# A change to a kernel

A Trainium2 kernel in Tile. Each change is traced through the code before it is run; then its result is given, and at the end why.

## The inputs

From the reference program:

~~~python
D_MODEL = 2048
BATCH = 1
SEQ = 256
DEPTH = 2
N_MIXERS = 2
NORM_EPS = 1e-6
S5_GROUP = 16
S5_GROUPS = D_MODEL // S5_GROUP
S5_STATE = 64
S5_CHUNK = 1024
HEAD_DIM = 64
N_HEADS = D_MODEL // HEAD_DIM
KV_HEADS = N_HEADS // 8
GROUP = N_HEADS // KV_HEADS
Q_DIM = N_HEADS * HEAD_DIM
KV_DIM = KV_HEADS * HEAD_DIM
QKV_DIM = Q_DIM + 2 * KV_DIM
WINDOW = 128
ATTN_BLOCK = 128
D_FF = ((8 * D_MODEL // 3 + 255) // 256) * 256
kernel_name = "hybrid_s5_swa_sink_alibi_swiglu"
_drawn_inputs = setup_inputs
def setup_inputs(seed: int = 0) -> dict:
    key = jax.random.key(seed)
    ks = jax.random.split(key, 20)
    n_a = (DEPTH + 1) // 2
    n_b = DEPTH // 2
    nrm = jax.random.normal
    f32 = jnp.float32
    x = nrm(ks[0], (BATCH, SEQ, D_MODEL), f32)
    norm_mix = 1.0 + 0.02 * nrm(ks[1], (DEPTH, D_MODEL), f32)
    s5_a_re = -0.5 * jnp.exp(0.05 * nrm(ks[2], (n_a, S5_GROUPS, S5_STATE), f32))
    s5_a_im = math.pi * jnp.arange(S5_STATE, dtype=f32)[None, None, :] + 0.02 * nrm(ks[3], (n_a, S5_GROUPS, S5_STATE), f32)
    s5_log_step = jax.random.uniform(ks[4], (n_a, S5_GROUPS), f32, minval=math.log(1e-3), maxval=math.log(1e-1))
    s5_b_re = nrm(ks[5], (n_a, S5_GROUPS, S5_STATE, S5_GROUP), f32) * (2 * S5_GROUP) ** -0.5
    s5_b_im = nrm(ks[6], (n_a, S5_GROUPS, S5_STATE, S5_GROUP), f32) * (2 * S5_GROUP) ** -0.5
    s5_c_re = nrm(ks[7], (n_a, S5_GROUPS, S5_GROUP, S5_STATE), f32) * S5_STATE ** -0.5
    s5_c_im = nrm(ks[8], (n_a, S5_GROUPS, S5_GROUP, S5_STATE), f32) * S5_STATE ** -0.5
    s5_d = nrm(ks[9], (n_a, D_MODEL), f32)
    s5_w_glu = nrm(ks[10], (n_a, D_MODEL, 2 * D_MODEL), f32) * D_MODEL ** -0.5
    attn_w_qkv = nrm(ks[11], (n_b, D_MODEL, QKV_DIM), f32) * D_MODEL ** -0.5
    attn_b_qkv = 0.02 * nrm(ks[12], (n_b, QKV_DIM), f32)
    attn_sinks = 0.5 * nrm(ks[13], (n_b, N_HEADS), f32)
    attn_w_o = nrm(ks[14], (n_b, Q_DIM, D_MODEL), f32) * Q_DIM ** -0.5
    norm_ffn = 1.0 + 0.02 * nrm(ks[15], (DEPTH, D_MODEL), f32)
    ffn_w_gate = nrm(ks[16], (DEPTH, D_MODEL, D_FF), f32) * D_MODEL ** -0.5
    ffn_w_up = nrm(ks[17], (DEPTH, D_MODEL, D_FF), f32) * D_MODEL ** -0.5
    ffn_w_down = nrm(ks[18], (DEPTH, D_FF, D_MODEL), f32) * D_FF ** -0.5
    norm_final = 1.0 + 0.02 * nrm(ks[19], (D_MODEL,), f32)
    return {"x": x, "norm_mix": norm_mix, "s5_a_re": s5_a_re, "s5_a_im": s5_a_im,
            "s5_log_step": s5_log_step, "s5_b_re": s5_b_re, "s5_b_im": s5_b_im,
            "s5_c_re": s5_c_re, "s5_c_im": s5_c_im, "s5_d": s5_d, "s5_w_glu": s5_w_glu,
            "attn_w_qkv": attn_w_qkv, "attn_b_qkv": attn_b_qkv, "attn_sinks": attn_sinks,
            "attn_w_o": attn_w_o, "norm_ffn": norm_ffn, "ffn_w_gate": ffn_w_gate,
            "ffn_w_up": ffn_w_up, "ffn_w_down": ffn_w_down, "norm_final": norm_final}
def setup_inputs(seed=0):
    import zlib
    import numpy as np
    out = dict(_drawn_inputs(seed))
    spreads = {}
    factors = {'norm_mix': 4.409,
     's5_a_re': 8.0,
     'attn_b_qkv': 3.699,
     'norm_ffn': 2.814,
     'norm_final': 2.913}
    for name, (base, spread) in spreads.items():
        noise = np.random.default_rng([zlib.crc32(name.encode()), seed]).standard_normal(out[name].shape)
        drawn = base * np.exp(spread * noise) if base else spread * noise
        out[name] = __import__('jax').numpy.asarray(drawn.astype(out[name].dtype))
    for name, factor in factors.items():
        out[name] = (out[name] * factor).astype(out[name].dtype)
    return out
~~~

## The kernel

This version passes the check below. Parts that the changes do not touch are left out, as marked.

~~~python
from contextlib import ExitStack
import concourse.bass as bass
import concourse.tile as tile
from concourse import mybir
from concourse._compat import with_exitstack
from concourse.masks import make_identity
F32 = mybir.dt.float32
F32R = mybir.dt.float32r
I32 = mybir.dt.int32
AF = mybir.ActivationFunctionType
ALU = mybir.AluOpType
AX = mybir.AxisListType
PSUM = bass.MemoryType.PSUM
P = 128
D = 2048
T = 256
KT = D // P
NCH = D // 512
EPS = 1e-6
FF = 5632
FFC = FF // 512
FF_GROUPS = ((0, 1, 2), (3, 4, 5), (6, 7, 8), (9, 10))
G = 128
NS = 64
GC = 16
L = 4
NK = T // L
PAIRS = G // 2
HEADS = 32
HD = 64
WIN = 128
NEG = -1.0e30
MAGIC = 12582912.0
SIN_C = (-1.66666666e-01, 8.33333097e-03, -1.98408609e-04, 2.75252571e-06, -2.38889893e-08)
COS_C = (-0.5, 4.16666665e-02, -1.38888842e-03, 2.48010396e-05, -2.75246582e-07, 1.99073248e-09)
EXP_C = (1.0, 0.5, 0.16666415, 0.04166635, 0.00837516, 0.00139411)
def bc(ap, axis, n):
    v = ap.unsqueeze(axis)
    shape = list(v.shape)
    shape[axis] = n
    return v.to_broadcast(shape)
# ... lines 42 to 48 left out
):
    nc = tc.nc
    V, S, PL, PE = nc.vector, nc.scalar, nc.gpsimd, nc.tensor
    uid = [0]
    def nm(s):
        uid[0] += 1
        return f"{s}_{uid[0]}"
    x = x[0]
    out = out[0]
    cp = ctx.enter_context(tc.tile_pool(name="cp", bufs=1))
    pp = ctx.enter_context(tc.tile_pool(name="pp", bufs=4))
    def turned_tile(name):
        return pp.tile([P, 2, 4, T], F32R, tag="b8", name=nm(name))
    def normed_tile(name):
        return wp.tile([P, 2, 4, T], F32R, tag="xt", name=nm(name), bufs=4)
    class Weights:
        def __init__(self):
            self.src, self.raw, self.hl = [], [], []
            self.pools = []
            self.used = 0
        def add(self, ap):
            self.src.append(ap)
        def load(self, upto):
            while len(self.raw) < min(upto, len(self.src)):
                i = len(self.raw)
                t = pp.tile([P, 4, 512], F32, tag="raw", name=nm("raw"), bufs=2)
                nc.sync.dma_start(t, self.src[i].rearrange("(a p) n -> p a n", p=P))
                self.raw.append(t)
        def split(self, upto):
            while len(self.hl) < min(upto, len(self.src)):
                i = len(self.hl)
                self.load(i + 1)
                pool, n = self.pools[0]
                if len(self.pools) > 1:
                    at = i % sum(n for _, n in self.pools)
                    for pool, n in self.pools:
                        if at < n:
                            break
                        at -= n
                hi = pool.tile([P, 4, 512], F32R, tag="wh", name=nm("wh"), bufs=n)
                lo = pool.tile([P, 4, 512], F32R, tag="wl", name=nm("wl"), bufs=n)
                S.activation(hi, self.raw[i], AF.Copy)
                V.tensor_tensor(lo, self.raw[i], hi.bitcast(F32), op=ALU.subtract)
                self.hl.append((hi, lo))
        def next(self):
            i = self.used
            self.used += 1
            self.split(i + 3)
            self.load(i + 5)
            return self.hl[i]
    W = Weights()
# ... lines 100 to 103 left out
    def add_ffn(i):
        def gu(c):
            for w in (w_gate, w_up):
                for q in range(4):
                    W.add(w[i, 512 * q : 512 * (q + 1), 512 * c : 512 * (c + 1)])
        def down(g):
            for n in range(NCH):
                for c in FF_GROUPS[g]:
                    W.add(w_down[i, 512 * c : 512 * (c + 1), 512 * n : 512 * (n + 1)])
        ffn_order(gu, down)
    def ffn_order(gu, down):
        done = 0
        for g, chunks in enumerate(FF_GROUPS):
            for n, c in enumerate(chunks):
                gu(c)
                if n == 0 and g > 0:
                    down(g - 1)
        down(len(FF_GROUPS) - 1)
    add_ffn(0)
    for c in (4, 0, 1, 2, 3):
# ... lines 124 to 129 left out
    ident = cp.tile([P, P], F32, name="ident")
    make_identity(nc, ident)
    def s5():
        gt = []
        st = ExitStack()
        with st:
            sp = st.enter_context(tc.tile_pool(name="s5", bufs=1))
            ps = st.enter_context(tc.tile_pool(name="s5ps", bufs=8, space=PSUM))
            def big(shape, name):
                return sp.tile(shape, F32, tag="b8", name=nm(name), bufs=12)
            def lent(shape, name):
                return pp.tile(shape, F32, tag="b8", name=nm(name))
            def bank(shape, name="ps"):
                return ps.tile(shape, F32, tag="ps", name=nm(name))
            early = ExitStack()
            vst = ExitStack()
            vp = vst.enter_context(tc.tile_pool(name="s5v", bufs=1, side="right"))
            ep = early.enter_context(tc.tile_pool(name="s5early", bufs=1))
            are = ep.tile([G, NS], F32, name="are")
            aim = ep.tile([G, NS], F32, name="aim")
            ls = ep.tile([G, 1], F32, name="ls")
            gn = ep.tile([G, GC], F32, name="gn")
            nc.sync.dma_start(ls, log_step[0].unsqueeze(1))
            nc.scalar.dma_start(are, a_re[0])
            nc.sync.dma_start(aim, a_im[0])
            xv = x.rearrange("(k j) d -> k j d", j=L)
            xk = [big([NK, D], "xk") for _ in range(L)]
            Bn = lent([G, 2, NS, GC], "Bn")
            Cn = lent([G, GC, 2, NS], "Cn")
            nc.scalar.dma_start(gn, norm_mix[0].rearrange("(g c) -> g c", c=GC))
            nc.sync.dma_start(xk[0], xv[:, 0, :])
            nc.sync.dma_start(xk[1], xv[:, 1, :])
            nc.sync.dma_start(Bn[:, 0], b_re[0])
            nc.sync.dma_start(xk[2], xv[:, 2, :])
            nc.sync.dma_start(Bn[:, 1], b_im[0])
            nc.sync.dma_start(xk[3], xv[:, 3, :])
            drow = sp.tile([PAIRS, 32], F32, name="drow")
            grow_ = sp.tile([PAIRS, 32], F32, name="grow_")
            nc.sync.dma_start(drow, d_skip[0].rearrange("(a b) -> a b", b=32))
            nc.sync.dma_start(grow_, norm_mix[0].rearrange("(a b) -> a b", b=32))
            nc.sync.dma_start(Cn[:, :, 0], c_re[0])
            nc.sync.dma_start(Cn[:, :, 1], c_im[0])
            W.load(2)
            one = sp.tile([P, 1], F32, name="one")
            V.memset(one, 1.0)
            warm = sp.tile([P, 2], F32, name="warm")
            S.activation(warm[:, 0:1], one, AF.Sqrt)
            io = ep.tile([P, 1], I32, name="io")
            PL.iota(io, pattern=[[0, 1]], base=0, channel_multiplier=1)
            ib = ep.tile([P, 1], I32, name="ib")
            V.tensor_scalar(ib, io, 4, 1, ALU.logical_shift_right, ALU.bitwise_and)
            mask = sp.tile([P, 2], F32, name="mask")
            V.tensor_copy(mask[:, 1:2], ib)
            V.tensor_scalar(mask[:, 0:1], mask[:, 1:2], -1.0, 1.0, ALU.mult, ALU.add)
            sgn = sp.tile([P, 1], F32, name="sgn")
            V.memset(sgn[:NS], 1.0)
            V.memset(sgn[NS:], -1.0)
            def lay(nat, name, sign):
                o = big([P, G, GC], name)
                for c4 in range(0, GC, 4):
                    pt = bank([P, 4, G])
                    for c in range(4):
                        PE.transpose(pt[:, c], nat(c4 + c), ident)
                    S.activation(o[:, :, c4 : c4 + 4], pt.rearrange("p c g -> p g c"), AF.Copy, scale=sign)
                return o
            def swapped(a, name, s0, s1):
                o = big([P, G, GC], name)
                V.tensor_scalar(o[:NS], a[NS:], s0, None, ALU.mult)
                V.tensor_scalar(o[NS:], a[:NS], s1, None, ALU.mult)
                return o
            ssq = sp.tile([NK, L], F32, name="ssq")
            for j in range(L):
                junk = big([NK, D], "junk")
                S.activation(junk, xk[j], AF.Square, accum_out=ssq[:, j : j + 1])
            for ri in range(2):
                PL.tensor_tensor(Bn[:, ri], Bn[:, ri], bc(gn, 1, NS), op=ALU.mult)
            B1 = lay(lambda c: Bn.rearrange("p r s c -> p (r s) c")[:, :, c], "B1", 1.0)
            n_small = [0]
            def small(shape, dt=F32):
                n_small[0] += 1
                return ep.tile(shape, dt, name=f"sm{n_small[0]}")
            def exp(t, shape):
                a, n, r, p = small(shape), small(shape), small(shape), small(shape)
                V.tensor_scalar(a, t, -87.0, 88.0, ALU.max, ALU.min)
                V.tensor_scalar(n, a, 1.4426950408889634, MAGIC, ALU.mult, ALU.add)
                V.tensor_scalar(n, n, MAGIC, None, ALU.subtract)
                V.scalar_tensor_tensor(r, n, -0.693359375, a, ALU.mult, ALU.add)
                V.scalar_tensor_tensor(r, n, 2.12194440e-4, r, ALU.mult, ALU.add)
                V.tensor_scalar(p, r, EXP_C[-1], None, ALU.mult)
                for c in EXP_C[-2::-1]:
                    V.scalar_tensor_tensor(p, p, c, r, ALU.add, ALU.mult)
                e = small(shape, I32)
                V.tensor_scalar(e, n, 127.0, 8388608.0, ALU.add, ALU.mult)
                V.scalar_tensor_tensor(p, p, 1.0, e.bitcast(F32), ALU.add, ALU.mult)
# ... lines 224 to 245 left out
            LP = ep.tile([G, L, 2, NS], F32, name="LP")
# ... lines 247 to 249 left out
            def cmul(o, a, b, n):
                br = bc(b[:, 0, 0], 1, n)
                bi = bc(b[:, 0, 1], 1, n)
                t = ep.tile([G, L, NS], F32, tag="cm", name=nm("cm"), bufs=2)[:, :n]
                u = ep.tile([G, L, NS], F32, tag="cm", name=nm("cm"), bufs=2)[:, :n]
                V.tensor_tensor(o[:, :, 0], a[:, :, 0], br, op=ALU.mult)
                V.tensor_tensor(t, a[:, :, 1], bi, op=ALU.mult)
                V.tensor_tensor(o[:, :, 1], a[:, :, 1], br, op=ALU.mult)
                V.tensor_tensor(u, a[:, :, 0], bi, op=ALU.mult)
                V.tensor_tensor(o[:, :, 0], o[:, :, 0], t, op=ALU.subtract)
                V.tensor_tensor(o[:, :, 1], o[:, :, 1], u, op=ALU.add)
            r0 = rms_scale(sp, ssq, [NK, L])
            XQ = ep.tile([G, L, 2, NS], F32, name="XQ")
# ... lines 263 to 266 left out
            V.reciprocal(iv, den)
            V.tensor_scalar(nr, LP[:, 0, 0], -1.0, None, ALU.add)
            cmul(LP[:, 1:2], LP[:, 0:1], LP[:, 0:1], 1)
            V.tensor_tensor(u, LP[:, 0, 1], aim, op=ALU.mult)
# ... lines 271 to 278 left out
            cmul(XQ[:, 2::-1], LP[:, 0:3], XQ[:, 3:4], 3)
            B2 = swapped(B1, "B2", -1.0, 1.0)
            XQT = sp.tile([P, L, 2, G], F32, name="XQT")
            LPT = sp.tile([P, L, 2, G], F32, name="LPT")
            for src, dst in ((XQ, XQT), (LP, LPT)):
                two = ep.tile([G, L, 2, 2, NS], F32, tag="two", name=nm("two"), bufs=2)
                for hf in range(2):
                    v = src.rearrange("p l r s -> p (l r) s")[:, 4 * hf : 4 * hf + 4]
                    (S.copy if hf else V.tensor_copy)(
                        two.rearrange("p l r e s -> p (l r) e s")[:, 4 * hf : 4 * hf + 4], bc(v, 2, 2)
                    )
                for hf in range(2):
                    pt = bank([P, 2, 2, G])
                    for a in range(2):
                        for ri in range(2):
                            PE.transpose(pt[:, a, ri], two[:, 2 * hf + a, ri].rearrange("p e s -> p (e s)"), ident)
                    (S.copy if hf else V.tensor_copy)(dst[:, 2 * hf : 2 * hf + 2], pt)
            U = []
            def tokens(q):
                xs = big([NK, 16, L, 32], "xs")
                for j in range(L):
                    S.activation(
                        xs[:, :, j], xk[j][:, 512 * q : 512 * q + 512].rearrange("p (a b) -> p a b", b=32),
                        AF.Copy, scale=r0[:, j : j + 1],
                    )
                u = big([P, 16, 2, NK], "U")
                for b in range(2):
                    pu = bank([P, 8, NK])
                    for i in range(8):
                        PE.transpose(pu[:, i], xs[:, 8 * b + i].rearrange("p j b -> p (j b)"), ident[:NK, :NK])
                    S.activation(u[:, 8 * b : 8 * b + 8, 0], pu, AF.Copy, scale=mask[:, 0:1])
                    V.tensor_scalar(u[:, 8 * b : 8 * b + 8, 1], pu, mask[:, 1:2], None, ALU.mult)
                U.append(u)
            for q in range(2):
                tokens(q)
            drows = sp.tile([PAIRS, L, 32], F32, name="drows")
            PL.tensor_tensor(drow, drow, grow_, op=ALU.mult)
            PL.tensor_copy(drows, bc(drow, 1, L))
            cols = sp.tile([P, PAIRS], F32, name="cols")
            pc = bank([P, PAIRS])
            PE.transpose(pc, drows.rearrange("p j b -> p (j b)"), ident[:PAIRS, :PAIRS])
            V.tensor_copy(cols, pc)
            early.close()
            lp = st.enter_context(tc.tile_pool(name="s5late", bufs=1))
            Vt = [vp.tile([P, NK, 2, 32], F32, name=f"V{hf}") for hf in range(2)]
            X = []
            def turned_x(q, b):
                px = bank([P, 4, P], "px")
                for i in range(4):
                    PE.transpose(px[:, i], X[q][:, 4 * b + i].rearrange("p j b -> p (j b)"), ident)
                xt = lp.tile([P, 4, P], F32, tag="xt", name=nm("xt"), bufs=3)
                S.copy(xt, px)
                return xt
            def added(q, b, xt):
                pv = bank([P, 4, 2, NK], "pv")
                for i in range(4):
                    PE.matmul(pv[:, i], xt[:, i], U[q][:, 4 * b + i].rearrange("p g k -> p (g k)"),
                              start=True, stop=True)
                p0 = 16 * (q % 2) + 4 * b
                for g2 in range(2):
                    for ri in range(2):
                        (V.tensor_copy if g2 and ri else S.copy)(
                            Vt[q // 2][g2 * NS : (g2 + 1) * NS, :, ri, p0 : p0 + 4].rearrange("p k a -> p a k"),
                            pv[ri * NS : (ri + 1) * NS, :, g2],
                        )
            ahead = []
            for q in range(4):
                gs = slice(32 * q, 32 * q + 32)
                X.append(lent([P, 16, L, 32], "X"))
                tmp = big([P, 16, L, 32], "tmp")
                for o, ri, b, eng in ((tmp, 1, B2, PL), (X[q], 0, B1, V)):
                    for j in range(L):
                        eng.tensor_tensor(
                            o[:, :, j].rearrange("p a (g c) -> p a g c", g=2),
                            bc(XQT[:, j, ri, gs].rearrange("p (a g) -> p a g", g=2), 3, GC),
                            b[:, gs].rearrange("p (a g) c -> p a g c", g=2), op=ALU.mult,
                        )
                V.tensor_tensor(X[q], X[q], tmp, op=ALU.add)
                if q == 0:
                    tokens(2)
                    tokens(3)
                if q == 1:
                    C1 = lay(lambda c: Cn[:, c].rearrange("p r s -> p (r s)"), "C1", sgn)
                for b in range(4):
                    ahead.append((q, b, turned_x(q, b)))
                    if len(ahead) > 1:
                        added(*ahead.pop(0))
            added(*ahead.pop(0))
            C2 = swapped(C1, "C2", 1.0, -1.0)
            WS = sp.tile([P, 2, 2, 2, 32], F32, name="WS")
            for g2 in range(2):
                pr = slice(g2 * NS, (g2 + 1) * NS)
                for ri in range(2):
                    V.tensor_copy(WS[pr, 0, ri], LPT[pr, 3, 0, g2::2].rearrange("p (h a) -> p h a", h=2))
                V.tensor_copy(WS[pr, 1, 0], LPT[pr, 3, 1, g2::2].rearrange("p (h a) -> p h a", h=2))
                V.tensor_scalar(
                    WS[pr, 1, 1], LPT[pr, 3, 1, g2::2].rearrange("p (h a) -> p h a", h=2), -1.0, None, ALU.mult
                )
            tc.keep_in_program_order(S.activation(warm[:, 1:2], one, AF.Gelu_apprx_tanh))
            KO = lp.tile([P, PAIRS, GC], F32, name="KO")
            for q in range(4):
                pk = bank([P, 16, 32], "pk")
                for i in range(16):
                    PE.matmul(
                        pk[:, i], X[q][:, i].rearrange("p j b -> p (j b)"),
                        C1[:, 32 * q + 2 * i : 32 * q + 2 * i + 2, :], start=True, stop=True,
                    )
                ko = KO[:, 16 * q : 16 * q + 16]
                k1 = lp.tile([P, 16, GC], F32, tag="k1", name=nm("k1"), bufs=2)
                S.activation(ko, pk[:, :, 0:GC], AF.Copy, scale=mask[:, 0:1])
                S.activation(k1, pk[:, :, GC : 2 * GC], AF.Copy, scale=mask[:, 1:2])
                PL.tensor_tensor(ko, ko, k1, op=ALU.add)
            idm = lp.tile([P, GC], F32, name="idm")
            PL.tensor_tensor(idm, ident[:, 96:112], ident[:, 112:128], op=ALU.add)
            dd = big([P, PAIRS, GC], "dd")
            r3 = slice(96, 128)
            PL.tensor_tensor(dd[r3], bc(cols[r3], 2, GC), bc(idm[r3], 1, PAIRS), op=ALU.mult)
            PL.tensor_tensor(KO[r3], KO[r3], dd[r3], op=ALU.add)
            M = []
            for hf in range(2):
                m = lent([P, 32, L, GC], "M")
                PL.memset(m, 0.0)
                for j in range(L):
                    for jj in range(j, L):
                        s_ = 3 - (jj - j)
                        S.copy(
                            m[32 * j : 32 * j + 32, :, jj, :],
                            KO[32 * s_ : 32 * s_ + 32, 32 * hf : 32 * hf + 32],
                        )
                M.append(m)
            py = []
            for m in range(8):
                py.append(bank([P, 4, 2, L * GC], "py"))
                for h in range(2):
                    for i in range(4):
                        pair = 8 * m + 4 * h + i
                        for g2 in range(2):
                            PE.matmul(
                                py[m][h * NK : (h + 1) * NK, i, g2], U[pair // 16][:, pair % 16, g2],
                                M[pair // 32][:, pair % 32].rearrange("p a b -> p (a b)"),
                                start=i == 0 and g2 == 0, stop=False,
                            )
            Tt = []
            for q in range(4):
                gs = slice(32 * q, 32 * q + 32)
                t_ = big([P, 32, L, GC], "T")
                tmp = big([P, 32, L, GC], "tmpT")
                lr = LPT[:, :, 0, gs].rearrange("p l g -> p g l")
                li = LPT[:, :, 1, gs].rearrange("p l g -> p g l")
                PL.tensor_tensor(t_, bc(C1[:, gs], 2, L), bc(lr, 3, GC), op=ALU.mult)
                PL.tensor_tensor(tmp, bc(C2[:, gs], 2, L), bc(li, 3, GC), op=ALU.mult)
                PL.tensor_tensor(t_, t_, tmp, op=ALU.add)
                Tt.append(t_)
            St = [None] * 4
            for k in range(NK):
                if k:
                    for hf in range(2):
                        a = Vt[hf][:, k - 1]
                        v = Vt[hf][:, k]
                        t_ = lp.tile([P, 2, 2, 32], F32, tag="sc", name=nm("sc"), bufs=4)
# ... lines 439 to 441 left out
                if k in (31, 47, 57, 63):
                    k0 = {31: 0, 47: 32, 57: 48, 63: 58}[k]
                    k1 = min(k, NK - 2) + 1
                    for q in range(4):
                        if k == 31:
                            St[q] = big([P, 16, 2, NK], "S")
                            PL.memset(St[q][:, :, :, 0:1], 0.0)
                        for g2 in range(2):
                            for ri in range(2):
                                eng = V.tensor_copy if k == 63 and ri else S.copy
                                eng(
                                    St[q][ri * NS : (ri + 1) * NS, :, g2, k0 + 1 : k1 + 1],
                                    Vt[q // 2][
                                        g2 * NS : (g2 + 1) * NS, k0:k1, ri, 16 * (q % 2) : 16 * (q % 2) + 16
                                    ].rearrange("p k a -> p a k"),
                                )
            vst.close()
            W.pools.append((ctx.enter_context(tc.tile_pool(name="w0", bufs=1, side="right")), 2))
            W.split(2)
            def turned(m, y):
                pt = bank([P, L, 2, NK], "pt")
                for j in range(L):
                    PE.transpose(pt[:, j], y[:, j].rearrange("p g c -> p (g c)"), ident)
                if m % 2 == 0:
                    gt.append(turned_tile("gt"))
                a0 = 2 * (m % 2)
                hi = gt[-1][:, 0, a0 : a0 + 2].rearrange("p h (k j) -> p h k j", j=L)
                lo = gt[-1][:, 1, a0 : a0 + 2].rearrange("p h (k j) -> p h k j", j=L)
                for h in range(2):
                    v = pt[:, :, h].rearrange("p j k -> p k j")
                    S.copy(hi[:, h], v)
                    V.tensor_tensor(lo[:, h], v, hi[:, h].bitcast(F32), op=ALU.subtract)
            last = None
            for m in range(8):
                for h in range(2):
                    for i in range(4):
                        pair = 8 * m + 4 * h + i
                        q, pq = pair // 16, pair % 16
                        for g2 in range(2):
                            PE.matmul(
                                py[m][h * NK : (h + 1) * NK, i, g2], St[q][:, pq, g2],
                                Tt[q][:, 2 * pq + g2].rearrange("p a b -> p (a b)"),
                                start=False, stop=i == 3 and g2 == 1,
                            )
                y = lp.tile([P, L, 8, GC], F32, tag="y", name=nm("y"), bufs=3)
                S.activation(
                    y.rearrange("p j g c -> p g j c"), py[m].rearrange("p a b (j c) -> p (a b) j c", j=L),
                    AF.Gelu_apprx_tanh,
                )
                if last:
                    turned(*last)
                last = (m, y)
            turned(*last)
        return gt
    def rms_scale(pool, ssq, shape):
        v = pool.tile(shape, F32, tag="rv", name=nm("rv"), bufs=2)
        s = pool.tile(shape, F32, tag="rs", name=nm("rs"), bufs=2)
        y = pool.tile(shape, F32, tag="ry", name=nm("ry"), bufs=2)
        t = pool.tile(shape, F32, tag="rt", name=nm("rt"), bufs=2)
        V.tensor_scalar(v, ssq, 1.0 / D, EPS, ALU.mult, ALU.add)
        S.activation(s, v, AF.Sqrt)
        V.reciprocal(y, s)
        V.tensor_tensor(t, y, y, op=ALU.mult)
        V.scalar_tensor_tensor(t, t, -0.5, v, ALU.mult, ALU.mult)
        V.scalar_tensor_tensor(y, t, 1.5, y, ALU.add, ALU.mult)
        return y
    left = []
    def linear(xt, n_pieces=None):
        n_pieces = n_pieces or len(xt)
        acc = [pacc.tile([P, 512], F32, tag="acc", name=nm("acc")) for _ in range(2)]
# ... lines 512 to 526 left out
    def normed(n, g):
        o = normed_tile("xT")
        for a in range(4):
            kt = 4 * n + a
            pt = ptr.tile([P, 2, P], F32, tag="tr", name=nm("tr"))
            for t in range(2):
                PE.transpose(pt[:, t], h[t][:, kt * P : (kt + 1) * P], ident)
            v = pt.rearrange("p t c -> p (t c)")
            gc = gcol[:, g, kt : kt + 1]
            S.activation(o[:, 0, a], v, AF.Copy, scale=gc)
            V.scalar_tensor_tensor(o[:, 1, a], v, gc, o[:, 0, a].bitcast(F32), ALU.mult, ALU.subtract)
        return o
    class Norm:
        def __init__(self, g):
            self.g = g
            self.ssq = wp.tile([P, 2, NCH], F32, tag="ssq", name=nm("ssq"), bufs=2)
            self.xt = [None] * NCH
        def chunk(self, n):
            for t in range(2):
                junk = wp.tile([P, 512], F32, tag="junk", name=nm("junk"), bufs=2)
                S.activation(
                    junk, h[t][:, 512 * n : 512 * n + 512], AF.Square, accum_out=self.ssq[:, t, n : n + 1]
                )
            if self.g is not None:
                left.append(lambda: self.xt.__setitem__(n, normed(n, self.g)))
        def scale(self):
            s = wp.tile([P, 2], F32, tag="ss", name=nm("ss"), bufs=2)
            V.tensor_reduce(s, self.ssq, AX.X, ALU.add)
            return rms_scale(wp, s, [P, 2])
    def tmp2(name, bufs=4):
        return wp.tile([P, 512], F32, tag=name, name=nm(name), bufs=bufs)
    def glu(norm):
        for c in range(NCH):
            pa = linear(gt)
            pb = linear(gt)
            for t in range(2):
                hc = h[t][:, 512 * c : 512 * c + 512]
                sg = tmp2("act")
                S.activation(sg, pb[t], AF.Sigmoid)
                V.tensor_tensor(sg, pa[t], sg, op=ALU.mult)
                V.tensor_tensor(hc, hc, sg, op=ALU.add)
            norm.chunk(c)
    def swiglu(norm, out_norm):
        ht = {}
        r = [None]
        def turned(c, hm):
            o = turned_tile("hT")
            for t in range(2):
                pt = ptr.tile([P, 4, P], F32, tag="tr", name=nm("tr"))
                for a in range(4):
                    PE.transpose(pt[:, a], hm[t][:, a * P : (a + 1) * P], ident)
                ts_ = slice(t * P, (t + 1) * P)
                S.copy(o[:, 0, :, ts_], pt)
                V.tensor_tensor(o[:, 1, :, ts_], pt, o[:, 0, :, ts_].bitcast(F32), op=ALU.subtract)
            ht[c] = o
# ... lines 582 to 594 left out
        def down(g):
            xt = Later(ht, FF_GROUPS[g])
            for n in range(NCH):
                acc = linear(xt, len(FF_GROUPS[g]))
                for t in range(2):
                    hc = h[t][:, 512 * n : 512 * n + 512]
                    V.tensor_tensor(hc, hc, acc[t], op=ALU.add)
                if g == len(FF_GROUPS) - 1:
                    out_norm.chunk(n)
        ffn_order(gu, down)
    class Later:
        def __init__(self, d, keys):
            self.d, self.keys = d, keys
        def __getitem__(self, i):
            return self.d[self.keys[i]]
    def attention(norm, out_norm):
        with tc.tile_pool(name="at", bufs=1) as ap:
            ji = ap.tile([P, 384], I32, name="ji")
            PL.iota(ji[:, 0:128], pattern=[[1, 128]], base=0, channel_multiplier=-1)
            PL.iota(ji[:, 128:384], pattern=[[1, 256]], base=-WIN, channel_multiplier=-1)
            nd = ap.tile([P, 384], F32, name="nd")
# ... lines 616 to 622 left out
            sk = ap.tile([P, HEADS], F32, name="sk")
            nc.gpsimd.dma_start(sk, sinks[0].unsqueeze(0).to_broadcast([P, HEADS]))
            def bias(c):
                b = ap.tile([P, 512], F32, tag="bias", name=nm("bias"), bufs=2)
                nc.gpsimd.dma_start(b, b_qkv[0, 512 * c : 512 * c + 512].unsqueeze(0).to_broadcast([P, 512]))
                return b
            acc = linear(norm.xt)
            r = norm.scale()
            r8 = ap.tile([P, 2], F32, name="r8")
            V.tensor_scalar(r8, r, HD ** -0.5, None, ALU.mult)
            b = bias(4)
            kv = ap.tile([P, 2, 512], F32, name="kv")
            for t in range(2):
                V.scalar_tensor_tensor(kv[:, t], acc[t], r[:, t : t + 1], b, ALU.mult, ALU.add)
            kT = ap.tile([P, 4, 2, P], F32, name="kT")
            def turn_k():
                for t in range(2):
                    pt = ptr.tile([HD, 4, P], F32, tag="tr", name=nm("tr"))
                    for c in range(4):
                        PE.transpose(pt[:, c], kv[:, t, HD * c : HD * c + HD], ident)
                    S.copy(kT[:HD, :, t], pt)
                    V.tensor_copy(kT[HD:, :, t], pt)
            left.append(turn_k)
            ot = []
            def heads(c, q):
                st = {}
                def turn_q():
                    st["qT"] = ap.tile([P, 4, 2, P], F32, tag="qT", name=nm("qT"), bufs=2)
                    for t in range(2):
                        pt = ptr.tile([P, 4, P], F32, tag="tr", name=nm("tr"))
                        for a in range(4):
                            PE.transpose(pt[:, a], q[:, t, a * P : (a + 1) * P], ident)
                        (S.copy if t else V.tensor_copy)(st["qT"][:, :, t], pt)
                    ot.append(turned_tile("oT"))
                def scores(g4):
                    s = ap.tile([P, 4, 384], F32, tag="sc", name=nm("sc"), bufs=2)
                    mx = ap.tile([P, 4, 2], F32, tag="mx", name=nm("mx"), bufs=2)
                    for i in range(4):
# ... lines 661 to 663 left out
                        sp_ = pat.tile([P, 384], F32, tag="at", name=nm("at"))
# ... lines 665 to 674 left out
                    es = ap.tile([P, 4, 2], F32, tag="es", name=nm("es"), bufs=2)
                    V.tensor_tensor(es, mx, skb, op=ALU.add)
                    S.activation(es, es, AF.Exp)
                    sm = ap.tile([P, 4, 2], F32, tag="sm", name=nm("sm"), bufs=2)
# ... lines 679 to 688 left out
                def values(g4):
                    s = st[g4]
                    for pr in range(2):
                        po = pat.tile([P, 2, P], F32, tag="at", name=nm("po"))
                        for e in range(2):
                            i = 2 * pr + e
                            pt = ptr.tile([P, 3, P], F32, tag="tr", name=nm("tr"))
                            for b3 in range(3):
                                PE.transpose(pt[:, b3], s[:, i, b3 * P : (b3 + 1) * P], ident)
                            pT = ap.tile([P, 3, P], F32, tag="pT", name=nm("pT"), bufs=3)
# ... lines 699 to 709 left out
            for c in range(4):
# ... lines 711 to 713 left out
                q = ap.tile([P, 2, 512], F32, tag="q", name=nm("q"), bufs=2)
# ... lines 715 to 724 left out
    wp = ctx.enter_context(tc.tile_pool(name="wp", bufs=1))
    pacc = ctx.enter_context(tc.tile_pool(name="pacc", bufs=4, space=PSUM))
    ptr = ctx.enter_context(tc.tile_pool(name="ptr", bufs=2, space=PSUM))
    pat = ctx.enter_context(tc.tile_pool(name="pat", bufs=2, space=PSUM))
    W.pools.append((wp, 1))
    h = [wp.tile([P, D], F32, name=f"h{t}") for t in range(2)]
    for t in range(2):
        nc.scalar.dma_start(h[t], x[t * P : (t + 1) * P, :])
    grow = wp.tile([3 * KT, P], F32, name="grow")
    for i, v in enumerate((norm_ffn[0], norm_mix[1], norm_ffn[1])):
        nc.scalar.dma_start(grow[i * KT : (i + 1) * KT], v.rearrange("(a p) -> a p", p=P))
    gcol = wp.tile([P, 3, KT], F32, name="gcol")
    pg_ = ptr.tile([P, 3 * KT], F32, tag="tr", name=nm("tr"))
    PE.transpose(pg_, grow, ident[: 3 * KT, : 3 * KT])
    V.tensor_copy(gcol.rearrange("p a b -> p (a b)"), pg_)
    def dump():
        for t in range(2):
            nc.sync.dma_start(out[t * P : (t + 1) * P, :], h[t])
    n0 = Norm(0)
    glu(n0)
    if stage == "h1":
        left.clear()
        return dump()
    n1 = Norm(1)
    swiglu(n0, n1)
    if stage == "h2":
        left.clear()
        return dump()
    n2 = Norm(2)
    attention(n1, n2)
# ... lines 755 to 760 left out
    nf = pp.tile([P, D], F32, tag="b8", name="nf")
# ... lines 762 to 765 left out
_INS = ["x", "norm_mix", "s5_a_re", "s5_a_im", "s5_log_step", "s5_b_re", "s5_b_im", "s5_c_re", "s5_c_im",
        "s5_d", "s5_w_glu", "attn_w_qkv", "attn_b_qkv", "attn_sinks", "attn_w_o", "norm_ffn",
        "ffn_w_gate", "ffn_w_up", "ffn_w_down", "norm_final"]
_OUTS = [((1, 256, 2048), "float32")]
def kernel(**inputs):
# ... lines 771 to 777 left out
    for name in _INS:
        a = _np.ascontiguousarray(inputs[name])
        arrays[f"in_{name}_dram"] = a
        args.append(nc.dram_tensor(f"in_{name}_dram", a.shape, _mybir.dt.from_np(a.dtype), kind="ExternalInput").ap())
    for i, (shape, dtype) in enumerate(_OUTS):
        dt = _mybir.dt.from_np(_np.dtype(dtype))
        args.append(nc.dram_tensor(f"out_{i}_dram", shape, dt, kind="ExternalOutput").ap())
# ... lines 785 to 789 left out
~~~

## The check

Each version is built for the chip and then run in the instruction-level simulator with its race detector on. The run must end, and the outputs must be finite and agree with the reference within bounds. A version can fail by a data race, a semaphore race, a deadlock, NaN or inf, wrong values, a read of memory that it has not written, or a refusal by the build. The simulator fills memory that was never written with NaN and refuses most reads of bytes that still belong to an earlier tile. Tile gives a tile its slot at its first write; tiles of one tag take their slots in the order in which the code first writes them, while other ready work may be reordered; a deadlock over slots is found when the kernel is built.

## Change 1, to the kernel above

~~~diff
--- before.py
+++ after.py
@@ -129,6 +129,7 @@
     add_ffn(1)
     ident = cp.tile([P, P], F32, name="ident")
     make_identity(nc, ident)
+    gcol = cp.tile([P, 3, KT], F32, name="gcol")
     def s5():
         gt = []
         st = ExitStack()
@@ -153,16 +154,19 @@
             nc.scalar.dma_start(are, a_re[0])
             nc.sync.dma_start(aim, a_im[0])
             xv = x.rearrange("(k j) d -> k j d", j=L)
-            xk = [big([NK, D], "xk") for _ in range(L)]
+            xk = [big([P, D // 2], "xk") for _ in range(L)]
+            def load_x(j):
+                for ph in range(2):
+                    nc.sync.dma_start(xk[j][ph * NK : (ph + 1) * NK], xv[:, j, ph * (D // 2) : (ph + 1) * (D // 2)])
             Bn = lent([G, 2, NS, GC], "Bn")
             Cn = lent([G, GC, 2, NS], "Cn")
             nc.scalar.dma_start(gn, norm_mix[0].rearrange("(g c) -> g c", c=GC))
-            nc.sync.dma_start(xk[0], xv[:, 0, :])
-            nc.sync.dma_start(xk[1], xv[:, 1, :])
+            load_x(0)
+            load_x(1)
             nc.sync.dma_start(Bn[:, 0], b_re[0])
-            nc.sync.dma_start(xk[2], xv[:, 2, :])
+            load_x(2)
             nc.sync.dma_start(Bn[:, 1], b_im[0])
-            nc.sync.dma_start(xk[3], xv[:, 3, :])
+            load_x(3)
             drow = sp.tile([PAIRS, 32], F32, name="drow")
             grow_ = sp.tile([PAIRS, 32], F32, name="grow_")
             nc.sync.dma_start(drow, d_skip[0].rearrange("(a b) -> a b", b=32))
@@ -197,13 +201,24 @@
                 V.tensor_scalar(o[:NS], a[NS:], s0, None, ALU.mult)
                 V.tensor_scalar(o[NS:], a[:NS], s1, None, ALU.mult)
                 return o
-            ssq = sp.tile([NK, L], F32, name="ssq")
+            ssq = sp.tile([P, L], F32, name="ssq")
             for j in range(L):
-                junk = big([NK, D], "junk")
+                junk = big([P, D // 2], "junk")
                 S.activation(junk, xk[j], AF.Square, accum_out=ssq[:, j : j + 1])
+            both = sp.tile([P, 2, NK], F32, name="both")
+            for ph in range(2):
+                PL.tensor_tensor(both[:, ph], ident[:, :NK], ident[:, NK:], op=ALU.add)
+            pss = bank([P, L])
+            PE.matmul(pss, both.rearrange("p a b -> p (a b)"), ssq, start=True, stop=True)
             for ri in range(2):
                 PL.tensor_tensor(Bn[:, ri], Bn[:, ri], bc(gn, 1, NS), op=ALU.mult)
             B1 = lay(lambda c: Bn.rearrange("p r s c -> p (r s) c")[:, :, c], "B1", 1.0)
+            grow = ep.tile([3 * KT, P], F32, name="grow")
+            for i, v in enumerate((norm_ffn[0], norm_mix[1], norm_ffn[1])):
+                nc.scalar.dma_start(grow[i * KT : (i + 1) * KT], v.rearrange("(a p) -> a p", p=P))
+            pg = bank([P, 3 * KT])
+            PE.transpose(pg, grow, ident[: 3 * KT, : 3 * KT])
+            S.copy(gcol.rearrange("p a b -> p (a b)"), pg)
             n_small = [0]
             def small(shape, dt=F32):
                 n_small[0] += 1
@@ -258,7 +273,7 @@
                 V.tensor_tensor(u, a[:, :, 0], bi, op=ALU.mult)
                 V.tensor_tensor(o[:, :, 0], o[:, :, 0], t, op=ALU.subtract)
                 V.tensor_tensor(o[:, :, 1], o[:, :, 1], u, op=ALU.add)
-            r0 = rms_scale(sp, ssq, [NK, L])
+            r0 = rms_scale(sp, pss, [P, L])
             XQ = ep.tile([G, L, 2, NS], F32, name="XQ")
             nr, den, iv, u, w = (small(sh) for _ in range(5))
             V.tensor_tensor(den, are, are, op=ALU.mult)
@@ -293,31 +308,30 @@
                         for ri in range(2):
                             PE.transpose(pt[:, a, ri], two[:, 2 * hf + a, ri].rearrange("p e s -> p (e s)"), ident)
                     (S.copy if hf else V.tensor_copy)(dst[:, 2 * hf : 2 * hf + 2], pt)
-            U = []
-            def tokens(q):
-                xs = big([NK, 16, L, 32], "xs")
-                for j in range(L):
-                    S.activation(
-                        xs[:, :, j], xk[j][:, 512 * q : 512 * q + 512].rearrange("p (a b) -> p a b", b=32),
-                        AF.Copy, scale=r0[:, j : j + 1],
-                    )
-                u = big([P, 16, 2, NK], "U")
+            U, xs = [], []
+            def tokens(t):
+                if t % 2 == 0:
+                    xs.append(big([P, 16, L, 32], "xs"))
+                    for j in range(L):
+                        S.activation(
+                            xs[-1][:, :, j],
+                            xk[j][:, 256 * t : 256 * t + 512].rearrange("p (a b) -> p a b", b=32),
+                            AF.Copy, scale=r0[:, j : j + 1],
+                        )
+                u = big([P, 2, 8, 2, NK], "U")
                 for b in range(2):
-                    pu = bank([P, 8, NK])
-                    for i in range(8):
-                        PE.transpose(pu[:, i], xs[:, 8 * b + i].rearrange("p j b -> p (j b)"), ident[:NK, :NK])
-                    S.activation(u[:, 8 * b : 8 * b + 8, 0], pu, AF.Copy, scale=mask[:, 0:1])
-                    V.tensor_scalar(u[:, 8 * b : 8 * b + 8, 1], pu, mask[:, 1:2], None, ALU.mult)
-                U.append(u)
-            for q in range(2):
-                tokens(q)
-            drows = sp.tile([PAIRS, L, 32], F32, name="drows")
-            PL.tensor_tensor(drow, drow, grow_, op=ALU.mult)
-            PL.tensor_copy(drows, bc(drow, 1, L))
-            cols = sp.tile([P, PAIRS], F32, name="cols")
-            pc = bank([P, PAIRS])
-            PE.transpose(pc, drows.rearrange("p j b -> p (j b)"), ident[:PAIRS, :PAIRS])
-            V.tensor_copy(cols, pc)
+                    pu = bank([P, 4, 2, NK])
+                    for i in range(4):
+                        PE.transpose(
+                            pu[:, i], xs[-1][:, 8 * (t % 2) + 4 * b + i].rearrange("p j b -> p (j b)"), ident
+                        )
+                    v = pu.rearrange("p a h k -> p h a k")
+                    S.activation(u[:, :, 4 * b : 4 * b + 4, 0], v, AF.Copy, scale=mask[:, 0:1])
+                    V.tensor_scalar(u[:, :, 4 * b : 4 * b + 4, 1], v, mask[:, 1:2], None, ALU.mult)
+                U.append(u.rearrange("p h a g k -> p (h a) g k"))
+            def at(pair):
+                return pair % 32 // 8, pair // 32 * 8 + pair % 8
+            tokens(0)
             early.close()
             lp = st.enter_context(tc.tile_pool(name="s5late", bufs=1))
             Vt = [vp.tile([P, NK, 2, 32], F32, name=f"V{hf}") for hf in range(2)]
@@ -329,42 +343,46 @@
                 xt = lp.tile([P, 4, P], F32, tag="xt", name=nm("xt"), bufs=3)
                 S.copy(xt, px)
                 return xt
-            def added(q, b, xt):
+            def added(t, b, xt):
                 pv = bank([P, 4, 2, NK], "pv")
                 for i in range(4):
-                    PE.matmul(pv[:, i], xt[:, i], U[q][:, 4 * b + i].rearrange("p g k -> p (g k)"),
+                    PE.matmul(pv[:, i], xt[:, i], U[t][:, 4 * b + i].rearrange("p g k -> p (g k)"),
                               start=True, stop=True)
-                p0 = 16 * (q % 2) + 4 * b
+                p0 = 8 * t + 4 * (b % 2)
                 for g2 in range(2):
                     for ri in range(2):
                         (V.tensor_copy if g2 and ri else S.copy)(
-                            Vt[q // 2][g2 * NS : (g2 + 1) * NS, :, ri, p0 : p0 + 4].rearrange("p k a -> p a k"),
+                            Vt[b // 2][g2 * NS : (g2 + 1) * NS, :, ri, p0 : p0 + 4].rearrange("p k a -> p a k"),
                             pv[ri * NS : (ri + 1) * NS, :, g2],
                         )
+            def split_groups(ap, t):
+                v = ap.rearrange("p (h g) -> p h g", h=2) if len(ap.shape) == 2 else ap.rearrange(
+                    "p (h g) c -> p h g c", h=2)
+                return v[:, :, 16 * t : 16 * t + 16]
             ahead = []
-            for q in range(4):
-                gs = slice(32 * q, 32 * q + 32)
+            for t in range(4):
                 X.append(lent([P, 16, L, 32], "X"))
                 tmp = big([P, 16, L, 32], "tmp")
-                for o, ri, b, eng in ((tmp, 1, B2, PL), (X[q], 0, B1, V)):
+                for o, ri, b, eng in ((tmp, 1, B2, PL), (X[t], 0, B1, V)):
                     for j in range(L):
                         eng.tensor_tensor(
-                            o[:, :, j].rearrange("p a (g c) -> p a g c", g=2),
-                            bc(XQT[:, j, ri, gs].rearrange("p (a g) -> p a g", g=2), 3, GC),
-                            b[:, gs].rearrange("p (a g) c -> p a g c", g=2), op=ALU.mult,
+                            o[:, :, j].rearrange("p (h a) (g c) -> p h a g c", g=2, h=2),
+                            bc(split_groups(XQT[:, j, ri], t).rearrange("p h (a g) -> p h a g", g=2), 4, GC),
+                            split_groups(b, t).rearrange("p h (a g) c -> p h a g c", g=2), op=ALU.mult,
                         )
-                V.tensor_tensor(X[q], X[q], tmp, op=ALU.add)
-                if q == 0:
-                    tokens(2)
-                    tokens(3)
-                if q == 1:
+                V.tensor_tensor(X[t], X[t], tmp, op=ALU.add)
+                if t < 3:
+                    tokens(t + 1)
+                if t == 1:
                     C1 = lay(lambda c: Cn[:, c].rearrange("p r s -> p (r s)"), "C1", sgn)
                 for b in range(4):
-                    ahead.append((q, b, turned_x(q, b)))
+                    ahead.append((t, b, turned_x(t, b)))
                     if len(ahead) > 1:
                         added(*ahead.pop(0))
             added(*ahead.pop(0))
-            C2 = swapped(C1, "C2", 1.0, -1.0)
+            C2 = big([P, G, GC], "C2")
+            S.copy(C2[:NS], C1[NS:])
+            S.mul(C2[NS:], C1[:NS], -1.0)
             WS = sp.tile([P, 2, 2, 2, 32], F32, name="WS")
             for g2 in range(2):
                 pr = slice(g2 * NS, (g2 + 1) * NS)
@@ -375,35 +393,43 @@
                     WS[pr, 1, 1], LPT[pr, 3, 1, g2::2].rearrange("p (h a) -> p h a", h=2), -1.0, None, ALU.mult
                 )
             tc.keep_in_program_order(S.activation(warm[:, 1:2], one, AF.Gelu_apprx_tanh))
-            KO = lp.tile([P, PAIRS, GC], F32, name="KO")
-            for q in range(4):
+            drows = sp.tile([PAIRS, L, 32], F32, name="drows")
+            PL.tensor_tensor(drow, drow, grow_, op=ALU.mult)
+            PL.tensor_copy(drows, bc(drow, 1, L))
+            cols = sp.tile([P, PAIRS], F32, name="cols")
+            pc = bank([P, PAIRS])
+            PE.transpose(pc, drows.rearrange("p j b -> p (j b)"), ident[:PAIRS, :PAIRS])
+            V.tensor_copy(cols, pc)
+            KO = lp.tile([P, 4, 16, GC], F32, name="KO")
+            idm = lp.tile([P, GC], F32, name="idm")
+            PL.tensor_tensor(idm, ident[:, 96:112], ident[:, 112:128], op=ALU.add)
+            r3 = slice(96, 128)
+            for t in range(4):
                 pk = bank([P, 16, 32], "pk")
                 for i in range(16):
-                    PE.matmul(
-                        pk[:, i], X[q][:, i].rearrange("p j b -> p (j b)"),
-                        C1[:, 32 * q + 2 * i : 32 * q + 2 * i + 2, :], start=True, stop=True,
-                    )
-                ko = KO[:, 16 * q : 16 * q + 16]
+                    g0 = 2 * (32 * (i // 8) + 8 * t + i % 8)
+                    PE.matmul(pk[:, i], X[t][:, i].rearrange("p j b -> p (j b)"), C1[:, g0 : g0 + 2, :],
+                              start=True, stop=True)
                 k1 = lp.tile([P, 16, GC], F32, tag="k1", name=nm("k1"), bufs=2)
-                S.activation(ko, pk[:, :, 0:GC], AF.Copy, scale=mask[:, 0:1])
+                S.activation(KO[:, t], pk[:, :, 0:GC], AF.Copy, scale=mask[:, 0:1])
                 S.activation(k1, pk[:, :, GC : 2 * GC], AF.Copy, scale=mask[:, 1:2])
-                PL.tensor_tensor(ko, ko, k1, op=ALU.add)
-            idm = lp.tile([P, GC], F32, name="idm")
-            PL.tensor_tensor(idm, ident[:, 96:112], ident[:, 112:128], op=ALU.add)
-            dd = big([P, PAIRS, GC], "dd")
-            r3 = slice(96, 128)
-            PL.tensor_tensor(dd[r3], bc(cols[r3], 2, GC), bc(idm[r3], 1, PAIRS), op=ALU.mult)
-            PL.tensor_tensor(KO[r3], KO[r3], dd[r3], op=ALU.add)
+                PL.tensor_tensor(KO[:, t], KO[:, t], k1, op=ALU.add)
+                dd = lp.tile([P, 2, 8, GC], F32, tag="dd", name=nm("dd"), bufs=2)
+                PL.tensor_tensor(
+                    dd[r3], bc(cols.rearrange("p (h a) -> p h a", h=2)[r3, :, 8 * t : 8 * t + 8], 3, GC),
+                    bc(bc(idm[r3], 1, 8), 1, 2), op=ALU.mult,
+                )
+                PL.tensor_tensor(KO[r3, t], KO[r3, t], dd[r3].rearrange("p h a c -> p (h a) c"), op=ALU.add)
             M = []
             for hf in range(2):
-                m = lent([P, 32, L, GC], "M")
+                m = lent([P, 2, 16, L, GC], "M")
                 PL.memset(m, 0.0)
                 for j in range(L):
                     for jj in range(j, L):
                         s_ = 3 - (jj - j)
                         S.copy(
-                            m[32 * j : 32 * j + 32, :, jj, :],
-                            KO[32 * s_ : 32 * s_ + 32, 32 * hf : 32 * hf + 32],
+                            m[32 * j : 32 * j + 32, :, :, jj, :],
+                            KO[32 * s_ : 32 * s_ + 32, 2 * hf : 2 * hf + 2],
                         )
                 M.append(m)
             py = []
@@ -413,9 +439,10 @@
                     for i in range(4):
                         pair = 8 * m + 4 * h + i
                         for g2 in range(2):
+                            t, a = at(pair)
                             PE.matmul(
-                                py[m][h * NK : (h + 1) * NK, i, g2], U[pair // 16][:, pair % 16, g2],
-                                M[pair // 32][:, pair % 32].rearrange("p a b -> p (a b)"),
+                                py[m][h * NK : (h + 1) * NK, i, g2], U[t][:, a, g2],
+                                M[t // 2][:, t % 2, a].rearrange("p a b -> p (a b)"),
                                 start=i == 0 and g2 == 0, stop=False,
                             )
             Tt = []
@@ -457,7 +484,6 @@
                                 )
             vst.close()
             W.pools.append((ctx.enter_context(tc.tile_pool(name="w0", bufs=1, side="right")), 2))
-            W.split(2)
             def turned(m, y):
                 pt = bank([P, L, 2, NK], "pt")
                 for j in range(L):
@@ -483,11 +509,13 @@
                                 Tt[q][:, 2 * pq + g2].rearrange("p a b -> p (a b)"),
                                 start=False, stop=i == 3 and g2 == 1,
                             )
-                y = lp.tile([P, L, 8, GC], F32, tag="y", name=nm("y"), bufs=3)
+                y = big([P, L, 8, GC], "y")
                 S.activation(
                     y.rearrange("p j g c -> p g j c"), py[m].rearrange("p a b (j c) -> p (a b) j c", j=L),
                     AF.Gelu_apprx_tanh,
                 )
+                if m in (3, 5):
+                    W.split(1 + m // 4)
                 if last:
                     turned(*last)
                 last = (m, y)
@@ -730,13 +758,6 @@
     h = [wp.tile([P, D], F32, name=f"h{t}") for t in range(2)]
     for t in range(2):
         nc.scalar.dma_start(h[t], x[t * P : (t + 1) * P, :])
-    grow = wp.tile([3 * KT, P], F32, name="grow")
-    for i, v in enumerate((norm_ffn[0], norm_mix[1], norm_ffn[1])):
-        nc.scalar.dma_start(grow[i * KT : (i + 1) * KT], v.rearrange("(a p) -> a p", p=P))
-    gcol = wp.tile([P, 3, KT], F32, name="gcol")
-    pg_ = ptr.tile([P, 3 * KT], F32, tag="tr", name=nm("tr"))
-    PE.transpose(pg_, grow, ident[: 3 * KT, : 3 * KT])
-    V.tensor_copy(gcol.rearrange("p a b -> p (a b)"), pg_)
     def dump():
         for t in range(2):
             nc.sync.dma_start(out[t * P : (t + 1) * P, :], h[t])
~~~

### Trace

1. Hunks in order.
 - `gcol` moves to `cp`, [P,3,16].
 - `xk[j]` becomes [P,1024], filled by two DMAs each through `load_x`.
 - `ssq` becomes [P,4]; new `both` and bank `pss`; new `grow` in `ep`, bank `pg`, with `gcol` written by ScalarE.
 - `rms_scale` reads `pss`.
 - `tokens` works on both channel halves; new `at(pair)`; the `drows`/`cols` block moves later.
 - `added` and the X loop are re-indexed, with a new `split_groups`; C2 is written by ScalarE.
 - KO is [P,4,16,16], `dd` is now an `lp` tag with two buffers, and `M` is [P,2,16,4,16].
 - `py` is re-indexed; `W.split` moves into the last loop; `y` moves to `big`. The old `gcol` block goes.

2. Are all bytes of `xk` written? `ph` 0 fills partitions 0:64 with columns 0:1024, and `ph` 1 fills 64:128 with 1024:2048. Each DMA is 64 by 1024 on both sides. Partition ph*64+k of `xk[j]` holds token 4k+j, half ph. All 128 partitions are covered before `Square`.

3. Does `pss` hold the full sum on both halves? `both[:, ph] = ident[:, :NK] + ident[:, NK:]` gives both[r, ph*64+m] = 1 where r mod 64 = m. The product `both.T @ ssq` gives ssq[m] + ssq[m+64] on row m and on row m+64. GpSimd reads only SBUF here. The output is 16 bytes in one bank. `rms_scale` reads it once, as the one PSUM input of `V.tensor_scalar(v, ssq, ...)`. Its later operands are SBUF tiles, so one PSUM operand is legal. Between `pss` and that read, banks are taken by four `lay` banks and `pg`, which all drain on their own; eight buffers suffice.

4. `grow`: three DMAs write 16 rows each, 48 in all, before the transpose with `ident[:48,:48]` into [128,48]. `S.copy` moves PSUM to `gcol`, under the outer name that `normed` captures. The first reader comes in `glu`, after `s5`. Closing `ep` only makes later tiles wait for the transpose.

5. `tokens`. t=0 reads `xk` columns 0:512 of both halves, 16 pairs each. t=2 reads 512:1024. t=1 and t=3 reuse `xs[-1]` at index 8*(1)+4b+i, up to 15. Thus t covers half-local pairs 8t..8t+7: t=1 gives 8..15, t=3 gives 24..31. Row ph*64+k becomes column ph*64+k, so `pu[:, i]` is [2,64], and four of them fill 4*128*4 = 2048 bytes, one bank. `v` is [P,2,4,64], as is `u[:, :, 4b:4b+4, 0]`. Merging (h a) is regular: the h step is 8*128 elements and the a step 128. Every slot of `u` is written.

6. `at`: pair 0 gives (0,0); pair 37 gives (0,13), that is half 1, local 5, 8+5 = 13; pair 63 gives (3,15). This matches step 5.

7. X loop shapes. `XQT[:, j, ri]` is [P,128]; split into [P,2,64], sliced to 16t:16t+16, then [P,2,8,2], and broadcast at axis 4 to [P,2,8,2,16]. `b` becomes [P,2,8,2,16], and `o[:, :, j]` the same. For t=3 the slice is 48:64, inside 64. Group 64h+16t+2a+g belongs to pair 32h+8t+a, as in U.

8. Is four free dims a refusal? The Trainium skill names the `tensor_tensor` layout as three 3-D patterns. Taken singly, the output collapses to (h a) step 128 by (g c) step 1, two dims. The scalar side is h step 64, (a g) step 1, c step 0, three dims. `b` is h step 1024 and 256 contiguous, two dims. Each operand fits if it is folded on its own. Whether the builder folds per operand is not printed; the encoding itself does not rule it out. This stays a residual risk.

9. `added`: b=0,1 go to `Vt[0]` at 8t+4(b%2), and b=2,3 to `Vt[1]`. For t=3, b=3, p0 = 28 and the end is 32. All 32 pair columns in each half are written once. `St` reads `Vt[q // 2]` at 16*(q%2), plain pair order, which agrees.

10. KO: g0 = 2*(32*(i//8)+8t+i%8); the last is 2*(32+24+7) = 126, ending at 128. `dd[r3]` is [32,2,8,16], the `cols` view [32,2,8] is broadcast at axis 3, and `idm` gets 8 then 2: the same shape. Only partitions 96:128 are written and read. `cols` is written before the loop. `M[t // 2][:, t % 2, a]` matches `KO[:, 2*hf : 2*hf+2]`; `memset` covers the zero blocks.

11. C2: `swapped(C1, 1.0, -1.0)` gave C1[64:] below and -C1[:64] above; the `S.copy` and `S.mul` pair gives the same.

12. `big` slots, 12. After the prologue: xk 4, B1, B2, xs, U0 = 8. t=0 adds tmp and U1 = 10. t=1 adds its tmp and xs1, and needs U2; tmp0 and xs0 drain without any later slot. Afterwards `xk` leaves. During Tt: U 4, C1, C2, T 4, leaving two for `tmpT`. The U tiles end with the first `py` matmuls, emitted before Tt. With St 4 and T 4 live, four slots remain for `y`. Each `y` is freed by `turned(*last)` one trip later. No cycle.

13. `lent` slots, 4: Bn, Cn, X0, X1. X2 waits for B1's transposes, X3 for C1's, emitted at t=1, before X3. M0 and M1 wait for the KO matmuls of X0 and X1, both earlier. PSUM at the end: py fills 8; each `turned` bank follows a Gelu read that frees py.

14. `W.split`: m=3 gives split(1), m=5 gives 1+1 = 2. The `w0` pool has two buffers for each tag, and index 2 comes later from `wp`. `hi` is written before `lo` reads it. `w0` takes 32 KiB where `vp` held 32 KiB.

15. Space. Gains while `ep` is open: `both` 512, `grow` 512, `gcol` 192, about 1.2 KiB. The printed tiles at that point: pp 48 KiB, `big` 96 KiB, vp 32 KiB, the rest of `sp` and `cp` near 12 KiB, `ep` near 15 KiB. That is roughly 203 KiB before the `small` tiles, and several of these sit in lines left out. The total cannot be formed; it is tight against the roughly 208 KiB usable. In `lp`, 6 KiB of `y` leaves and 2 KiB of `dd` comes.

16. Weighing. Indexing, ownership of bytes, slots and PSUM all close. The riskiest new access is the five-axis X product, closed by the `split_groups(...)` line, whose steps fold to at most three free dims per operand. A refusal through that fold or the 1.2 KiB growth remains possible but rests on unseen facts. The forecast is a pass.

Verdict before the run: it passes the check (chance of passing: 77 in 100).

### Result

The version passed the check.

## Why change 1 passed

A near version deadlocked:

~~~text
DeadlockException: Deadlock detected!
Tile raw_301_1862 (needed by I-1863, InstDMACopy from kernel.py::75) is waiting for a slot of tag 'raw' of pool 'pp' (bufs=2); all of that tag's slots are held by raw_7_109, raw_8_111.
Tile X_92_624 (needed by I-630, InstTensorTensor from kernel.py::368) is waiting for a slot of tag 'b8' of pool 'pp' (bufs=4); all of that tag's slots are held by Cn_6_91, X_41_358, X_57_439, X_75_534.
If the tiles on a line above must be live at the same time, raise bufs= for their tag or give some of them another tag.
  line 805, in kernel: with _tile.TileContext(nc) as tc:
~~~

From that version to this one:

~~~diff
--- before.py
+++ after.py
@@ -374,9 +374,10 @@
                 if t < 3:
                     tokens(t + 1)
+                if t == 1:
+                    C1 = lay(lambda c: Cn[:, c].rearrange("p r s -> p (r s)"), "C1", sgn)
                 for b in range(4):
                     ahead.append((t, b, turned_x(t, b)))
                     if len(ahead) > 1:
                         added(*ahead.pop(0))
-            C1 = lay(lambda c: Cn[:, c].rearrange("p r s -> p (r s)"), "C1", sgn)
             added(*ahead.pop(0))
             C2 = big([P, G, GC], "C2")
~~~

The tightest place is tag `b8` of `pp`, with four slots. They are first taken by `Bn`, `Cn`, `X[0]` and `X[1]`. `X[2]` takes the slot of `Bn`, whose last readers are the transposes of `B1`. `X[3]` needs the slot of `Cn`, whose last readers are the transposes of `C1`.

The version keeps `if t == 1:` with `C1 = lay(...)` inside the loop, before `X[2]` and `X[3]` and before the later `px` and `pv` banks. Nothing that `lay` needs then waits for `X[3]`.

The near version called `lay` after the loop. Its message has `X_92_624` waiting while `Cn_6_91` and three `X` tiles hold all four slots. The rule, from the stated slot order, is that one tag is first written in code order. The banks of `lay` under `ps`, and `C1` in the `b8` tag of `big`, then stand behind the last trip's `px`, `pv` and `tmp`, and the `px` transposes read `X[3]`. The three `X` tiles are also read by the later `pk` products. The moved `C1` line closes that cycle. The message does not name the middle of the cycle, so those tags are the likely link. The `raw` line is likely a consequence.

On a chip. No chip run of this version is shown, and a pass in the simulator leaves that open.

The trace in hindsight. The forecast was right. Step 13 decided it: "X3 for C1's, emitted at t=1, before X3" is the order that the near version lacked. Step 12 leaves `C1` out of its count at t=1. With it, four `xk`, `B1`, `B2`, U0 to U2, `tmp`, the second `xs` and `C1` make 12 of 12 once the first `tmp` and `xs` drain, so it still fits. The pass settles two open doubts: step 8, whether the builder takes the five-axis product, and step 15, whether the 1216 added bytes fit. Both had rested on unseen builder behaviour or on left-out lines.

To carry over. When a loop allocates more tiles of a tag than are free, list the holders in first-write order. Check that each holder's last reader, with the banks and outputs that reader needs, is emitted before the tile that takes over its slot.
